# A change to a kernel

A Trainium2 kernel in Tile for eight cores. Each change is traced through the code before it is run; then its result is given, and at the end why.

## The inputs

From the reference program:

~~~python
D_MODEL = 1024
BATCH = 1
SEQ = 2048
DEPTH = 1
CHUNK = 64
LRU_WIDTH = 512
LRU_HEADS = 8
LRU_HEAD_DIM = LRU_WIDTH // LRU_HEADS
LRU_CONV_WIDTH = 4
LRU_C = 8.0
GMLP_WIDTH = 512
GMLP_GROUPS = 4
GMLP_GROUP_DIM = GMLP_WIDTH // GMLP_GROUPS
GMLP_BLOCK = 128
MIX_WIDTH = LRU_WIDTH + GMLP_WIDTH
IN_COLS = 2 * LRU_WIDTH + 2 * GMLP_WIDTH
D_FF = 3 * D_MODEL
FFN_CONV_WIDTH = 3
N_MOD = 6
EPS = 1e-6
kernel_name = "hybrid_rglru_gmlp_convffn_block"
_first_inputs = setup_float32
_narrow_inputs = setup_float32
~~~

The reference program's inputs, by name, type and shape, before any split over the cores:

~~~text
x: bfloat16 [1, 2048, 1024]
c: bfloat16 [1, 1024]
w_ada: bfloat16 [1, 1024, 6144]
b_ada: bfloat16 [1, 6144]
g_mix_pre: bfloat16 [1, 1024]
g_mix_post: bfloat16 [1, 1024]
w_in: bfloat16 [1, 1024, 2048]
conv_w: bfloat16 [1, 4, 512]
conv_b: bfloat16 [1, 512]
w_rgate: bfloat16 [1, 8, 64, 64]
b_rgate: bfloat16 [1, 8, 64]
w_igate: bfloat16 [1, 8, 64, 64]
b_igate: bfloat16 [1, 8, 64]
lru_a: bfloat16 [1, 512]
v_norm_g: bfloat16 [1, 512]
v_norm_b: bfloat16 [1, 512]
w_spatial: bfloat16 [1, 4, 128, 128]
b_spatial: bfloat16 [1, 4, 128]
g_lru_out: bfloat16 [1, 512]
g_gmlp_out: bfloat16 [1, 512]
w_out: bfloat16 [1, 1024, 1024]
g_ffn_pre: bfloat16 [1, 1024]
g_ffn_post: bfloat16 [1, 1024]
w_up: bfloat16 [1, 1024, 6144]
ffn_conv_w: bfloat16 [1, 3, 6144]
ffn_conv_b: bfloat16 [1, 6144]
w_down: bfloat16 [1, 3072, 1024]
~~~

## The kernel

This version passes the check below. Parts that the changes do not touch are left out, as marked.

~~~python
import contextlib
from concourse import bass, mybir
from concourse.libnrt import (
    TRN2_NUM_CORES_PER_NODE,
    PhysicalAddress,
    get_dma_mask_from_physical,
    logical_to_physical_core_id,
)
from concourse.masks import make_identity
AF = mybir.ActivationFunctionType
OP = mybir.AluOpType
F32 = mybir.dt.float32
BF = mybir.dt.bfloat16
AX = mybir.AxisListType
ET = mybir.EngineType
EPS = 1e-6
ALL8 = ("core_a", "core_b", "hbm")
EARLY = 6
def input_shard_spec():
    return {"c": (None, ALL8), "w_ada": (None, ALL8, None)}
def kernel(tc, ins, outs):
    nc = tc.nc
    ins = {k: v[:] for k, v in ins.items()}
    out = outs[0][:][0]
    x = ins["x"][0]
    groups = [list(range(8))]
    w_in, w_out, w_up, w_down = (ins[k][0] for k in ("w_in", "w_out", "w_up", "w_down"))
    w_ada = ins["w_ada"][0]
    sync_dep = mybir.DependencyInfo(mybir.DependencyClass.Sync, mybir.DependencyReason.DATA)
    with (
        tc.sbuf_pool(name="const", bufs=1) as cp,
        tc.sbuf_pool(name="ring", bufs=8) as wp,
        tc.sbuf_pool(name="work", bufs=2) as tp,
        tc.psum_pool(name="ps", bufs=8) as pp,
        contextlib.ExitStack() as stack,
        tc.manual_schedule(engines={ET.PE, ET.Activation, ET.DVE, ET.Pool, ET.SP}),
    ):
        mp = stack.enter_context(tc.sbuf_pool(name="mid", bufs=1))
        def ps(shape=(128, 512), dt=F32):
            return pp.tile(list(shape), dt, tag="ps", name="ps")
        def rows(ap):
            return ap.flatten().rearrange("(r p) -> r p", p=128)
        V, A, P, T = nc.vector, nc.scalar, nc.gpsimd, nc.tensor
        flight = []
        def stream(dst, src, after=None):
            d = nc.sync.dma_start(out=dst, in_=src)
            if len(flight) >= 3:
                tc.add_manual_dep(d.ins, flight[-3], sync_dep, reason="bounded queue")
            if after is not None:
                tc.add_manual_dep(d.ins, after, sync_dep, reason="after a send")
            flight.append(d.ins.name)
        def kmaj(w, c0, after=None, nm="wk"):
            t = wp.tile([128, 8, 512], BF, tag="w", name=nm)
            src = w[:, c0 : c0 + 512].rearrange("(k p) c -> p k c", p=128)
            stream(t[:, 0:4, :], src[:, 0:4, :])
            stream(t[:, 4:8, :], src[:, 4:8, :], after)
            return t
        def rmaj(w, r0, after=None, nm="wr"):
            t = wp.tile([128, 4, 1024], BF, tag="w", name=nm)
            src = w[r0 : r0 + 512, :].rearrange("(k p) c -> p k c", p=128)
            stream(t[:, 0:2, :], src[:, 0:2, :])
            stream(t[:, 2:4, :], src[:, 2:4, :], after)
            return t
        ones = cp.tile([128, 512], BF, name="ones")
# ... lines 65 to 82 stand in the diff
        def rowset(names, eng, nm):
            n = sum(k for _, k in names)
            t = mp.tile([n, 128], BF, name=nm)
            off, pos = {}, 0
            for name, k in names:
                eng.dma_start(out=t[pos : pos + k, :], in_=rows(ins[name]))
                off[name] = pos
                pos += k
            return t, off
        pE, offE = rowset(
            [("b_ada", 48), ("g_mix_pre", 8), ("conv_w", 16), ("conv_b", 4), ("b_rgate", 4), ("b_igate", 4)], P, "pE"
# ... lines 94 to 103 left out
        hall = cp.tile([128, 9, 16], BF, name="hall")
        V.memset(hall[:, 0, :], 0.0)
        wg = []
        for nm in ("w_rgate", "w_igate"):
            t = cp.tile([128, 4, 128], BF, name="bd_" + nm)
            V.memset(t[:], 0.0)
            wg.append(t)
        zeros = mp.tile([128, 256], F32, name="zeros")
        V.memset(zeros[:], 0.0)
        vpid = V.partition_id()
        mask = cp.tile([128, 1], F32, name="mask")
        V.tensor_copy(out=mask[:], in_=mrow[:, bass.ds(vpid, 1)])
        def tiny(nm, n=1, p=128, bufs=2):
            return tp.tile([p, n], F32, tag=nm, name=nm, bufs=bufs)
        def pw(dst, src):
            n = src.shape[-1]
            P.tensor_tensor(out=dst, in0=src, in1=mhalf[: src.shape[0], 0:n], op=OP.pow)
        def keep_busy(n):
            pw_ = ps()
            for _ in range(n):
                T.matmul(pw_[:], lhsT=ones[:, 0:128], rhs=ones[:], start=True, stop=True)
        keep_busy(8)
        cth = cp.tile([128, 1], F32, name="cth")
        A.activation(cth[:], c_t[:], AF.Tanh, scale=0.5)
        chalf = cp.tile([128, 1], F32, name="chalf")
# ... lines 129 to 152 stand in the diff
        s = cp.tile([128, 4], F32, name="s")
        s2 = cp.tile([128, 4], F32, name="s2")
        acc = cp.tile([128, 4], F32, name="acc")
        relu = cp.tile([128, 4], F32, name="relu")
        sp = cp.tile([128, 4], F32, name="sp")
        sp2 = cp.tile([128, 4], F32, name="sp2")
        spm4 = cp.tile([128, 4], F32, name="spm4")
        def softplus():
            yield V.tensor_scalar(out=d[:], in0=e[:], scalar1=2.0, scalar2=None, op0=OP.add)
# ... lines 162 to 165 left out
            for kk in (13, 11, 9, 7, 5, 3):
                yield V.scalar_tensor_tensor(
                    out=acc[:], in0=acc[:], scalar=1.0 / kk, in1=s2[:], op0=OP.add, op1=OP.mult
                )
            yield V.tensor_scalar(
                out=relu[:], in0=la[:], scalar1=-1.0, scalar2=0.0, op0=OP.mult, op1=OP.max
            )
            yield V.scalar_tensor_tensor(out=acc[:], in0=acc[:], scalar=1.0, in1=s[:], op0=OP.add, op1=OP.mult)
            yield V.scalar_tensor_tensor(
                out=sp[:], in0=acc[:], scalar=2.0, in1=relu[:], op0=OP.mult, op1=OP.add
            )
            yield V.tensor_scalar(out=sp2[:], in0=sp[:], scalar1=2.0, scalar2=None, op0=OP.mult)
            yield V.tensor_scalar(out=spm4[:], in0=sp[:], scalar1=-4.0, scalar2=None, op0=OP.mult)
        soft = softplus()
        def step(n):
            for _ in range(n):
                next(soft, None)
        xn = mp.tile([128, 2, 1024], BF, tag="m4b", name="xn")
        scr = tp.tile([128, 1024], BF, tag="scq", name="scq")
# ... lines 185 to 191 stand in the diff
            sa, sb, sc, r = sums[t]
            A.activation(scr[:, 0:512], xb[:, t, 0:512], AF.Square, accum_out=sa[:])
            V.scalar_tensor_tensor(
# ... lines 195 to 216 stand in the diff
        def transp(t):
            for k in range(8):
                T.transpose(bank(k, 4 + t * 128, 132 + t * 128), xn[:, t, k * 128 : (k + 1) * 128], ident[:])
# ... lines 220 to 228 stand in the diff
        step(1)
        V.tensor_tensor(out=sh1[:], in0=sh1[:], in1=colE("b_ada", 0, 16), op=OP.add)
        step(1)
        V.scalar_tensor_tensor(
# ... lines 233 to 259 stand in the diff
        stream(t[:, 0:4, :], src0[:, 0:4, :])
        stream(t[:, 4:8, :], src0[:, 4:8, :], trig0)
        win[0] = t
        for i, nm in enumerate(("w_rgate", "w_igate")):
            wv = ins[nm][0].rearrange("(b two) i j -> two i b j", two=2)
            for h in range(2):
                nc.sync.dma_start(out=wg[i][h * 64 : h * 64 + 64, :, h * 64 : h * 64 + 64], in_=wv[h])
        ada25 = wp.tile([128, 4096], BF, tag="w", name="ada25")
        for h in range(2):
            stream(ada25[:, h * 2048 : h * 2048 + 2048], w_ada[:, 2048 + h * 2048 : 4096 + h * 2048])
        win[3] = kmaj(w_in, 1536, None, "win3")
        win[2] = kmaj(w_in, 1024, None, "win2")
        win[1] = kmaj(w_in, 512, None, "win1")
        wout = {}
        wout[0] = rmaj(w_out, 0, None, "wout0")
        wsp = mp.tile([128, 4, 128], BF, name="wsp")
        P.dma_start(out=wsp[:], in_=ins["w_spatial"][0].rearrange("g i j -> i g j"))
        vnb = mp.tile([128, 512], BF, name="vnb")
        P.dma_start(out=vnb[:], in_=ins["v_norm_b"].broadcast_to([128, 512]))
        bsp = mp.tile([1, 512], BF, name="bsp")
        P.dma_start(out=bsp[:], in_=ins["b_spatial"].rearrange("a g i -> a (g i)"))
        pL, offL = rowset(
            [("g_mix_post", 8), ("g_ffn_pre", 8), ("g_ffn_post", 8), ("g_lru_out", 4), ("g_gmlp_out", 4),
             ("v_norm_g", 4)], P, "pL",
        )
        pb = mp.tile([96, 128], BF, name="pb")
        pc = mp.tile([96, 128], BF, name="pc")
        fcw = rows(ins["ffn_conv_w"])
        P.dma_start(out=pb[:], in_=fcw[0:96, :])
        P.dma_start(out=pc[0:48, :], in_=fcw[96:144, :])
        P.dma_start(out=pc[48:96, :], in_=rows(ins["ffn_conv_b"]))
        av = mp.tile([128, 4, 256], F32, name="av")
        qv = mp.tile([128, 4, 256], F32, name="qv")
        hl = mp.tile([128, 4, 256], F32, name="hl")
        Ac = mp.tile([128, 4, 256], F32, name="Ac")
        carry = cp.tile([128, 2, 4], F32, name="carry")
# ... lines 296 to 302 stand in the diff
                )
        def z_out(b):
            zbs[b] = tp.tile([128, 259], BF, tag="zb", name="zb")
            V.tensor_copy(out=zbs[b][:], in_=pz[b][:])
            V.tensor_scalar(out=zbs[b][:, 0:3], in0=zbs[b][:, 0:3], scalar1=mask[:], scalar2=None, op0=OP.mult)
        def conv_mm(b):
            pxs[b] = ps((128, 256))
            for k in range(4):
                T.matmul(
                    pxs[b][:], lhsT=dconv[:, b, k, :], rhs=zbs[b][:, k : k + 256], start=(k == 0), stop=(k == 3)
                )
        def conv_out(b):
            xcbs[b] = tp.tile([128, 256], BF, tag="xcb", name="xcb", bufs=4)
            V.tensor_scalar(out=xcbs[b][:], in0=pxs[b][:], scalar1=colE("conv_b", b), scalar2=None, op0=OP.add)
        def gates_mm(b):
            pgs[b] = ps((128, 2, 256))
            for i in range(2):
                T.matmul(pgs[b][:, i, :], lhsT=wg[i][:, b, :], rhs=xcbs[b][:], start=True, stop=True)
        def gate_act(b):
            tr = tp.tile([128, 256], F32, tag="tr", name="tr")
            A.activation(tr[:], pgs[b][:, 0, :], AF.Tanh, scale=0.5, bias=hb[:, b : b + 1])
            ti = tp.tile([128, 256], F32, tag="ti", name="ti")
            A.activation(ti[:], pgs[b][:, 1, :], AF.Tanh, scale=0.5, bias=hb[:, 4 + b : 5 + b])
            A.activation(av[:, b, :], tr[:], AF.Exp, scale=spm4[:, b : b + 1], bias=spm4[:, b : b + 1])
            A.activation(qv[:, b, :], tr[:], AF.Tanh, scale=sp2[:, b : b + 1], bias=sp2[:, b : b + 1])
            tis[b] = ti
        def gate_vec(b):
            V.scalar_tensor_tensor(
                out=hl[:, b, :], in0=tis[b][:], scalar=1.0, in1=xcbs[b][:], op0=OP.add, op1=OP.mult
            )
            V.scalar_tensor_tensor(
                out=hl[:, b, :], in0=av[:, b, :], scalar=1.0, in1=hl[:, b, :], op0=OP.add, op1=OP.mult
            )
        def decay_scan(b):
            V.tensor_tensor_scan(
                out=Ac[:, b, :], data0=av[:, b, :], data1=zeros[:], initial=1.0, op0=OP.mult, op1=OP.add
            )
        uT = mp.tile([128, 2, 4, 128], BF, name="uT")
        gT = mp.tile([128, 2, 4, 128], BF, name="gT")
        vn = mp.tile([128, 2, 512], BF, name="vn")
        pv, pu, pg = {}, {}, {}
        def v_mm(t, k0=0, k1=8):
            if k0 == 0:
                pv[t] = ps()
            for k in range(k0, k1):
                T.matmul(
                    pv[t][:], lhsT=hT[:, k, 32 + t * 128 : 160 + t * 128], rhs=win[3][:, k, :],
                    start=(k == 0), stop=(k == 7),
                )
        def c_mm(dst, t, w):
            dst[t] = ps((128, 4, 128))
            for b in range(4):
                for k in range(8):
                    T.matmul(
                        dst[t][:, b, :], lhsT=w[:, k, b * 128 : (b + 1) * 128],
                        rhs=hT[:, k, 32 + t * 128 : 160 + t * 128], start=(k == 0), stop=(k == 7),
                    )
        def colL(name, i=0, n=1):
            return cL[:, offL[name] + i : offL[name] + i + n]
        z_mm(0)
        z_mm(1)
# ... lines 364 to 401 stand in the diff
        wsT = mp.tile([128, 4, 128], BF, name="wsT")
# ... lines 403 to 435 stand in the diff
            A.activation(gv[t][:], pv[t][:], AF.Gelu_apprx_tanh)
            st = tp.tile([128, 6], F32, tag="st", name="st")
            V.bn_stats(out=st[:], in_=gv[t][:])
            mv[t] = tp.tile([128, 2], F32, tag="mv", name="mv")
            V.bn_aggr(out=mv[t][:], in_=st[:])
            ve = tiny("ve")
            V.tensor_scalar(out=ve[:], in0=mv[t][:, 1:2], scalar1=EPS, scalar2=None, op0=OP.add)
            rvs[t] = tiny("rv")
            pw(rvs[t][:], ve[:])
        def v_norm(t):
# ... lines 446 to 462 stand in the diff
            for g in range(4):
                T.matmul(
                    sms[t][:, g, :], lhsT=vn[:, t, g * 128 : (g + 1) * 128], rhs=wsT[:, g, :], start=True, stop=True
                )
        def gmlp(t):
            sm = tp.tile([128, 4, 128], BF, tag="h", name="sm")
            for g in range(4):
                V.scalar_tensor_tensor(
                    out=sm[:, g, :], in0=sms[t][:, g, :], scalar=colL("v_norm_g", g), in1=Tb[:, g, :],
# ... lines 472 to 478 stand in the diff
            for b in range(4):
                V.scalar_tensor_tensor(
                    out=h[:, b, :], in0=Ac[:, b, t * 128 : t * 128 + 128], scalar=hin[:, b : b + 1],
# ... lines 482 to 501 stand in the diff
        def fl(t):
            return t[:].rearrange("p b r -> p (b r)")
# ... lines 504 to 546 stand in the diff
        wo = {}
        def wo_mm(t):
            pss = ps((128, 2))
            banks_ = {}
            for part in range(2):
                for half in range(2):
# ... lines 553 to 559 stand in the diff
                    if half == 0:
                        for b in range(4):
                            T.matmul(
                                pss[:, part : part + 1], lhsT=ysq[:, part * 4 + b, t, :], rhs=ones[:, 0:1],
                                start=(b == 0), stop=(b == 3),
                            )
# ... lines 566 to 572 stand in the diff
                ssy, ry = tiny(f"ssy{part}"), tiny(f"ry{part}")
                V.tensor_scalar(
                    out=ssy[:], in0=pss[:, part : part + 1], scalar1=1.0 / 512, scalar2=EPS, op0=OP.mult, op1=OP.add
                )
                pw(ry[:], ssy[:])
                rys.append(ry)
                if part == 0:
                    for half in range(2):
                        hs = slice(half * 512, (half + 1) * 512)
                        A.activation(yo[:, hs], banks_[0, half][:], AF.Copy, scale=ry[:])
            yield
            for half in range(2):
                hs = slice(half * 512, (half + 1) * 512)
                V.scalar_tensor_tensor(
                    out=yo[:, hs], in0=banks_[1, half][:], scalar=rys[1][:], in1=yo[:, hs], op0=OP.mult, op1=OP.add
                )
# ... lines 589 to 595 stand in the diff
                if half == 0:
                    s1, ro = tiny("s1"), tiny("ro")
                    V.tensor_scalar(
                        out=s1[:], in0=ss[:, 0:1], scalar1=ss[:, 1:2], scalar2=1024 * EPS, op0=OP.add, op1=OP.add
                    )
                    pw(ro[:], s1[:])
            yield
            ss3 = tiny("ss3", 2)
            scq = tp.tile([128, 1024], BF, tag="scq", name="scq")
            for half in range(2):
                hs = slice(half * 512, (half + 1) * 512)
                V.scalar_tensor_tensor(
                    out=x2[:, t, hs], in0=yq[:, hs], scalar=ro[:], in1=xb[:, t, hs], op0=OP.mult, op1=OP.add
                )
                A.activation(scq[:, hs], x2[:, t, hs], AF.Square, accum_out=ss3[:, half : half + 1])
            yield
            s3, r2 = tiny("s3"), tiny("r2")
            V.tensor_scalar(
                out=s3[:], in0=ss3[:, 0:1], scalar1=ss3[:, 1:2], scalar2=1024 * EPS, op0=OP.add, op1=OP.add
            )
            pw(r2[:], s3[:])
# ... lines 617 to 622 left out
            A.activation(xn2[:, t, 512:1024], x2[:, t, 512:1024], AF.Copy, scale=r32[:])
        def h2(t):
            for half in range(2):
                bank_ = ps((128, 4, 128), BF)
                for k in range(4):
                    kk = half * 4 + k
# ... lines 629 to 663 stand in the diff
            m = n - 2
            halves = []
# ... lines 666 to 672 stand in the diff
                    )
                cv = tp.tile([128, 256], F32, tag=f"cv{q}", name="cv")
                A.activation(
                    cv[:, 0:m], pf[:, 2:n], AF.Identity, scale=fcol[:, 96 + fb : 97 + fb],
                    bias=fcol[:, 144 + fb : 145 + fb],
                )
                V.scalar_tensor_tensor(
                    out=cv[:, 0:m], in0=pf[:, 1 : n - 1], scalar=fcol[:, 48 + fb : 49 + fb], in1=cv[:, 0:m],
                    op0=OP.mult, op1=OP.add,
                )
                co = tp.tile([128, 256], BF, tag=f"co{q}", name="co")
                V.scalar_tensor_tensor(
                    out=co[:, 0:m], in0=pf[:, 0:m], scalar=fcol[:, fb : fb + 1], in1=cv[:, 0:m],
                    op0=OP.mult, op1=OP.add,
                )
                halves.append(co)
# ... lines 689 to 695 stand in the diff
        pend = None
        jobs = [(f, 130, 128) for f in range(EARLY)]
        jobs += [(f, 0, 132) for f in range(EARLY)]
        jobs += [(f, 0, 258) for f in range(EARLY, 24)]
        for i, job in enumerate(jobs):
            if i == EARLY:
                h2(0)
                V.tensor_copy(
                    out=h2T[:, :, 30:32],
                    in_=hall[:, bass.ds(vpid, 1), :].rearrange("p r (k c) -> p (r k) c", k=8),
                )
            nxt = ffn(*job)
            if i < EARLY:
                next(n0, None)
# ... lines 710 to 724 stand in the diff
            for c0, n in chunks:
                p_ = ps((128, n))
                for f in range(24):
                    T.matmul(
                        p_[:], lhsT=act[:, f, t * 128 : t * 128 + 128], rhs=wdn[f // 4][:, f % 4, c0 : c0 + n],
                        start=(f == 0), stop=(f == 23),
                    )
                pd.append(p_)
            return pd
        def final(t, pd):
            yo = tp.tile([128, 1024], F32, tag="yo", name="yo")
            ss = tiny("ssf", 3)
            for i, (c0, n) in enumerate(chunks):
                sc_ = tp.tile([128, 512], BF, tag="sc_", name="sc_")
                A.activation(sc_[:, 0:n], pd[i][:], AF.Square, accum_out=ss[:, i : i + 1])
                V.tensor_tensor(out=yo[:, c0 : c0 + n], in0=pd[i][:], in1=G2[:, c0 : c0 + n], op=OP.mult)
                if i == 1:
                    sab = tiny("sab")
                    V.tensor_scalar(
                        out=sab[:], in0=ss[:, 0:1], scalar1=ss[:, 1:2], scalar2=1024 * EPS, op0=OP.add, op1=OP.add
                    )
            s1, ro = tiny("s1"), tiny("ro")
            V.tensor_tensor(out=s1[:], in0=ss[:, 2:3], in1=sab[:], op=OP.add)
            pw(ro[:], s1[:])
            for half in range(2):
                hs = slice(half * 512, (half + 1) * 512)
# ... lines 751 to 785 stand in the diff
~~~

## The check

Each version is built for the chip and then run in the instruction-level simulator with its race detector on. The run must end, and the outputs must be finite and agree with the reference within bounds. A version can fail by a data race, a semaphore race, a deadlock, NaN or inf, wrong values, a read of memory that it has not written, or a refusal by the build. The simulator fills memory that was never written with NaN and refuses most reads of bytes that still belong to an earlier tile. Tile gives a tile its slot at its first write; tiles of one tag take their slots in the order in which the code first writes them, while other ready work may be reordered; a deadlock over slots is found when the kernel is built.

## Change 1, to the kernel above

~~~diff
--- before.py
+++ after.py
@@ -65,18 +65,36 @@
         V.memset(ones[:], 1.0)
         dum = cp.tile([128, 1], F32, name="dum")
         A.activation(dum[:], ones[:, 0:1], AF.Tanh)
+        parts, everys = [], []
+        for i, n in enumerate((16, 32)):
+            parts.append(cp.tile([128, n], F32, name=f"part{i}"))
+            everys.append(cp.tile([128, 8, n], F32, name=f"every{i}"))
+        class Gather:
+            def __init__(self, dst, name):
+                self.dst = dst
+                self.ctx = tc.collective(replica_groups=groups, shared_outs=[dst], sems=1, stream=name)
+                self.cc = self.ctx.__enter__()
+            def send(self, src):
+                cc = self.cc
+                (recv,) = cc.sems
+                inc = cc.remote_dma_broadcast_einops(self.dst, src, remote_sem=recv, repeat="R p f -> S p R f")
+                trig = cc.last_trigger
+                cc.wait_inc(recv, inc, acquire=[self.dst])
+                self.ctx.__exit__(None, None, None)
+                return getattr(trig, "ins", trig).name
+        x_mod0 = Gather(everys[0][:], "mod0")
         c_t = cp.tile([128, 1], BF, name="c_t")
         nc.sync.dma_start(out=c_t[:], in_=ins["c"].rearrange("a p -> p a"))
         ada01 = mp.tile([128, 2048], BF, tag="m4a", name="ada01")
         for h in range(2):
             nc.sync.dma_start(out=ada01[:, h * 1024 : h * 1024 + 1024], in_=w_ada[:, h * 1024 : h * 1024 + 1024])
-        apid = A.partition_id()
+        la = cp.tile([128, 4], BF, name="la")
         xb = cp.tile([128, 2, 1024], BF, name="xb")
         xh = mp.tile([4, 1024], BF, name="xh")
-        A.dma_start(out=xh[:], in_=x[bass.ds((apid * 256 + 2044) % 2048, 4), :])
+        spid = nc.sync.partition_id()
+        nc.sync.dma_start(out=xh[:], in_=x[bass.ds((spid * 256 + 2044) % 2048, 4), :])
         for t in (1, 0):
-            A.dma_start(out=xb[:, t, :], in_=x[bass.ds(apid * 256 + t * 128, 128), :])
-        la = cp.tile([128, 4], BF, name="la")
+            nc.sync.dma_start(out=xb[:, t, :], in_=x[bass.ds(spid * 256 + t * 128, 128), :])
         nc.sync.dma_start(out=la[:], in_=ins["lru_a"][0].rearrange("(b p) -> p b", p=128))
         ident = cp.tile([128, 128], BF, name="ident")
         make_identity(nc, ident[:])
@@ -129,24 +147,14 @@
         V.tensor_scalar(out=chalf[:], in0=c_t[:], scalar1=0.5, scalar2=None, op0=OP.mult)
         cact = cp.tile([128, 1], BF, name="cact")
         V.scalar_tensor_tensor(out=cact[:], in0=cth[:], scalar=1.0, in1=chalf[:], op0=OP.add, op1=OP.mult)
-        parts, everys = [], []
-        for i, n in enumerate((16, 32)):
-            parts.append(cp.tile([128, n], F32, name=f"part{i}"))
-            everys.append(cp.tile([128, 8, n], F32, name=f"every{i}"))
         def mod_mm(pm, src, b0, b1):
             for b in range(b0, b1):
                 T.matmul(pm[:, b : b + 1], lhsT=src[:, b * 128 : (b + 1) * 128], rhs=cact[:], start=True, stop=True)
-        def allgather(dst, src, stream_):
-            with tc.collective(replica_groups=groups, shared_outs=[dst], sems=1, stream=stream_) as cc:
-                (recv,) = cc.sems
-                inc = cc.remote_dma_broadcast_einops(dst, src, remote_sem=recv, repeat="R p f -> S p R f")
-                trig = cc.last_trigger
-                cc.wait_inc(recv, inc, acquire=[dst])
-            return getattr(trig, "ins", trig).name
         pm0 = ps((128, 16))
         mod_mm(pm0, ada01, 0, 16)
         V.tensor_copy(out=parts[0][:], in_=pm0[:, 0:16])
-        trig0 = allgather(everys[0][:], parts[0][:], "mod0")
+        trig0 = x_mod0.send(parts[0][:])
+        x_mod1 = Gather(everys[1][:], "mod1")
         ab = cp.tile([128, 4], F32, name="ab")
         e = cp.tile([128, 4], F32, name="e")
         d = cp.tile([128, 4], F32, name="d")
@@ -185,7 +193,7 @@
         xhs = mp.tile([4, 1024], BF, name="xhs")
         sah, sch, rh = tiny("sah"), tiny("sch"), tiny("rh")
         A.activation(xhs[:], xh[:], AF.Square, accum_out=sah[0:4])
-        keep_busy(5)
+        keep_busy(6)
         rx = {}
         sums = {t: (tiny("sa"), tiny("sb"), tiny("sc"), tiny("r")) for t in (1, 0)}
         for t in (1, 0):
@@ -195,22 +203,22 @@
                 out=scr[:, 512:1024], in0=xb[:, t, 512:1024], scalar=1.0, in1=xb[:, t, 512:1024],
                 op0=OP.mult, op1=OP.mult, accum_out=sb[:],
             )
-            V.tensor_scalar(out=sc[:], in0=sb[:], scalar1=sa[:], scalar2=1024 * EPS, op0=OP.add, op1=OP.add)
-            pw(r[:], sc[:])
-            rx[t] = r
             if t == 1:
                 V.tensor_scalar(out=sch[0:4], in0=sah[0:4], scalar1=1024 * EPS, scalar2=None, op0=OP.add)
                 pw(rh[0:4], sch[0:4])
                 A.activation(ab[:], la[:], AF.Abs)
-        A.activation(e[:], ab[:], AF.Exp, scale=-1.0)
+                A.activation(e[:], ab[:], AF.Exp, scale=-1.0)
+            V.tensor_scalar(out=sc[:], in0=sb[:], scalar1=sa[:], scalar2=1024 * EPS, op0=OP.add, op1=OP.add)
+            pw(r[:], sc[:])
+            rx[t] = r
+        V.tensor_scalar(out=xn[:, 1, :], in0=xb[:, 1, :], scalar1=rx[1][:], scalar2=32.0, op0=OP.mult, op1=OP.mult)
+        V.tensor_scalar(out=xhs[:], in0=xh[:], scalar1=rh[0:4], scalar2=32.0, op0=OP.mult, op1=OP.mult)
         cE = cp.tile([128, 84], F32, name="cE")
         ptE = ps((128, 84), BF)
         T.transpose(ptE[:], pE[:], ident[0:84, 0:84])
         V.tensor_copy(out=cE[:], in_=ptE[:])
         def colE(name, i=0, n=1):
             return cE[:, offE[name] + i : offE[name] + i + n]
-        V.tensor_scalar(out=xn[:, 1, :], in0=xb[:, 1, :], scalar1=rx[1][:], scalar2=32.0, op0=OP.mult, op1=OP.mult)
-        V.tensor_scalar(out=xhs[:], in0=xh[:], scalar1=rh[0:4], scalar2=32.0, op0=OP.mult, op1=OP.mult)
         banks = [ps((128, 3, 260), BF) for _ in range(3)]
         def bank(k, lo, hi):
             return banks[k // 3][:, k % 3, lo:hi]
@@ -220,9 +228,14 @@
         transp(1)
         for k in range(8):
             T.transpose(bank(k, 0, 4), xhs[:, k * 128 : (k + 1) * 128], ident[0:4, 0:4])
-        keep_busy(2)
         V.tensor_scalar(out=xn[:, 0, :], in0=xb[:, 0, :], scalar1=rx[0][:], scalar2=32.0, op0=OP.mult, op1=OP.mult)
         transp(0)
+        step(2)
+        dconv = mp.tile([128, 4, 4, 128], BF, name="dconv")
+        def diag(b):
+            for k in range(4):
+                A.activation(dconv[:, b, k, :], ident[:], AF.Copy, scale=colE("conv_w", 4 * k + b))
+        diag(0)
         S1 = cp.tile([128, 8], F32, name="S1")
         sh1 = cp.tile([128, 16], F32, name="sh1")
         V.tensor_reduce(out=sh1[:], in_=everys[0][:].rearrange("p r f -> p f r"), axis=AX.X, op=OP.add)
@@ -233,27 +246,19 @@
             out=S1[:], in0=sh1[:, 8:16], scalar=1.0, in1=colE("g_mix_pre", 0, 8), op0=OP.add, op1=OP.mult
         )
         hT = mp.tile([128, 8, 288], BF, name="hT")
-        def modulate(dst, src, k, S, sh):
-            if k % 2 == 0:
+        def modulate(eng, dst, src, k, S, sh):
+            if eng is V:
                 V.tensor_scalar(
                     out=dst, in0=src, scalar1=S[:, k : k + 1], scalar2=sh[:, k : k + 1], op0=OP.mult, op1=OP.add
                 )
             else:
                 A.activation(dst, src, AF.Identity, scale=S[:, k : k + 1], bias=sh[:, k : k + 1])
-        for k in range(8):
-            modulate(hT[:, k, 28:288], bank(k, 0, 260), k, S1, sh1)
+        KORD = (0, 3, 1, 4, 2, 5, 6, 7)
+        for k in KORD:
+            modulate(A if k // 3 == 1 else V, hT[:, k, 28:288], bank(k, 0, 260), k, S1, sh1)
         hb = cp.tile([128, 8], F32, name="hb")
         V.tensor_scalar(out=hb[:], in0=colE("b_rgate", 0, 8), scalar1=0.5, scalar2=None, op0=OP.mult)
-        cwb = cp.tile([128, 16], BF, name="cwb")
-        V.tensor_copy(out=cwb[:], in_=colE("conv_w", 0, 16))
-        dconv = mp.tile([128, 4, 4, 128], BF, name="dconv")
-        def diag(b):
-            V.tensor_tensor(
-                out=dconv[:, b], in0=ident[:].unsqueeze(1).broadcast_to([128, 4, 128]),
-                in1=cwb[:].rearrange("p (k b) -> p b k", b=4)[:, b].unsqueeze(2).broadcast_to([128, 4, 128]),
-                op=OP.mult,
-            )
-        diag(0)
+        diag(1)
         win = {}
         t = wp.tile([128, 8, 512], BF, tag="w", name="win0")
         src0 = w_in[:, 0:512].rearrange("(k p) c -> p k c", p=128)
@@ -296,7 +301,7 @@
         pz, zbs, pxs, xcbs, pgs, tis = {}, {}, {}, {}, {}, {}
         def z_mm(b):
             pz[b] = ps((128, 259))
-            for k in range(8):
+            for k in KORD:
                 T.matmul(
                     pz[b][:], lhsT=win[0][:, k, b * 128 : (b + 1) * 128], rhs=hT[:, k, 29:288],
                     start=(k == 0), stop=(k == 7),
@@ -364,38 +369,43 @@
         z_out(0)
         step(2)
         conv_mm(0)
+        diag(2)
         z_mm(2)
         conv_out(0)
         z_out(1)
-        diag(1)
+        step(2)
         gates_mm(0)
         conv_mm(1)
-        step(12)
+        diag(3)
+        step(4)
         gate_act(0)
         z_mm(3)
         conv_out(1)
+        step(1)
         z_out(2)
-        diag(2)
+        step(20)
         gates_mm(1)
         conv_mm(2)
-        gate_vec(0)
         gate_act(1)
         conv_out(2)
+        gate_vec(0)
         z_out(3)
-        diag(3)
         pm1 = ps((128, 32))
         mod_mm(pm1, ada25, 0, 16)
         gates_mm(2)
         conv_mm(3)
-        decay_scan(0)
+        conv_out(3)
         gate_vec(1)
-        conv_out(3)
         gate_act(2)
         mod_mm(pm1, ada25, 16, 32)
         gates_mm(3)
         gate_act(3)
         V.tensor_copy(out=parts[1][:], in_=pm1[:, 0:32])
-        allgather(everys[1][:], parts[1][:], "mod1")
+        x_mod1.send(parts[1][:])
+        call = cp.tile([128, 8, 8], F32, name="call")
+        x_carry = Gather(call[:], "carry")
+        decay_scan(0)
+        gate_vec(2)
         cL = cp.tile([128, 36], F32, name="cL")
         ptL = ps((128, 36), BF)
         T.transpose(ptL[:], pL[:], ident[0:36, 0:36])
@@ -403,33 +413,71 @@
         ptW = ps((128, 4, 128), BF)
         for g in range(4):
             T.transpose(ptW[:, g, :], wsp[:, g, :], ident[:])
-        decay_scan(1)
-        gate_vec(2)
         V.tensor_copy(out=cL[:], in_=ptL[:])
         V.tensor_copy(out=wsT[:], in_=ptW[:])
         V.memset(wsT[64:128, :, 0:64], 0.0)
         v_mm(1)
+        fcol = cp.tile([128, 192], F32, name="fcol")
+        pt = ps((128, 192), BF)
+        T.transpose(pt[:, 0:96], pb[:], ident[0:96, 0:96])
+        T.transpose(pt[:, 96:192], pc[:], ident[0:96, 0:96])
+        decay_scan(1)
         decay_scan(2)
         gate_vec(3)
         decay_scan(3)
+        V.tensor_copy(out=carry[:, 0, :], in_=Ac[:, :, 255])
+        md = cp.tile([128, 32], F32, name="md")
+        V.tensor_reduce(out=md[:], in_=everys[1][:].rearrange("p r f -> p f r"), axis=AX.X, op=OP.add)
         Tb = mp.tile([128, 4, 128], F32, name="Tb")
         pT = ps((128, 4, 128))
         for g in range(4):
             T.matmul(pT[:, g, :], lhsT=vnb[:, g * 128 : (g + 1) * 128], rhs=wsT[:, g, :], start=True, stop=False)
             T.matmul(pT[:, g, :], lhsT=ones[0:1, 0:128], rhs=bsp[:, g * 128 : (g + 1) * 128], start=False, stop=True)
-        V.tensor_copy(out=Tb[:], in_=pT[:])
-        V.tensor_copy(out=carry[:, 0, :], in_=Ac[:, :, 255])
+        V.tensor_tensor(out=md[:], in0=md[:], in1=colE("b_ada", 16, 32), op=OP.add)
+        S2 = cp.tile([128, 8], F32, name="S2")
+        V.scalar_tensor_tensor(
+            out=S2[:], in0=md[:, 16:24], scalar=1.0, in1=colL("g_ffn_pre", 0, 8), op0=OP.add, op1=OP.mult
+        )
+        sh2 = md[:, 8:16]
+        gcs = {}
+        for nm, lo in (("g_mix_post", 0), ("g_ffn_post", 24)):
+            gcs[nm] = cp.tile([128, 8], BF, name="gc" + nm)
+            V.scalar_tensor_tensor(
+                out=gcs[nm][:], in0=md[:, lo : lo + 8], scalar=32.0, in1=colL(nm, 0, 8), op0=OP.mult, op1=OP.mult
+            )
+        def gate_rows(nm):
+            G = cp.tile([128, 1024], BF, name="G" + nm)
+            for half in range(2):
+                pG = ps()
+                for k in range(4):
+                    kk = half * 4 + k
+                    T.matmul(
+                        pG[:, k * 128 : (k + 1) * 128], lhsT=gcs[nm][:, kk : kk + 1].broadcast_to([128, 128]),
+                        rhs=ident[:], start=True, stop=True,
+                    )
+                A.copy(G[:, half * 512 : (half + 1) * 512], pG[:])
+            return G
         c_mm(pu, 1, win[2])
-        c_mm(pg, 1, win[1])
         for b in range(0, 4, 2):
             A.activation(qv[:, b : b + 2, :], qv[:, b : b + 2, :], AF.Sqrt, scale=0.25)
-        for b in range(4):
+        def bx(b):
             V.tensor_tensor(out=hl[:, b, :], in0=hl[:, b, :], in1=qv[:, b, :], op=OP.mult)
+        def state_scan(b):
             V.tensor_tensor_scan(
                 out=hl[:, b, :], data0=av[:, b, :], data1=hl[:, b, :], initial=0.0, op0=OP.mult, op1=OP.add
             )
+        bx(0)
+        bx(1)
+        state_scan(0)
+        bx(2)
+        state_scan(1)
+        bx(3)
+        state_scan(2)
+        state_scan(3)
         V.tensor_copy(out=carry[:, 1, :], in_=hl[:, :, 255])
-        call = cp.tile([128, 8, 8], F32, name="call")
+        A.copy(Tb[:], pT[:])
+        A.copy(fcol[:], pt[:])
+        c_mm(pg, 1, win[1])
         gv, mv, rvs = {}, {}, {}
         def v_stats(t):
             gv[t] = tp.tile([128, 512], F32, tag="gv", name="gv")
@@ -446,17 +494,9 @@
             V.tensor_scalar(
                 out=vn[:, t, :], in0=gv[t][:], scalar1=mv[t][:, 0:1], scalar2=rvs[t][:], op0=OP.subtract, op1=OP.mult
             )
-        ug, gg = {}, {}
         yb = mp.tile([128, 8, 2, 128], BF, tag="m4b", name="yb")
-        yg = mp.tile([128, 8, 2, 128], BF, name="yg")
         ysq = mp.tile([128, 8, 2, 128], BF, tag="m4a", name="ysq")
         hin = cp.tile([128, 4], F32, name="hin")
-        def g_scale(dst, src, t, name, nm):
-            dst[t] = tp.tile([128, 4, 128], BF, tag=nm, name=nm, bufs=1)
-            for b in range(4):
-                V.tensor_scalar(
-                    out=dst[t][:, b, :], in0=src[:, t, b, :], scalar1=colL(name, b), scalar2=None, op0=OP.mult
-                )
         sms = {}
         def gmlp_mm(t):
             sms[t] = ps((128, 4, 128))
@@ -472,7 +512,6 @@
                     op0=OP.mult, op1=OP.add,
                 )
             V.tensor_tensor(out=yb[:, 4:8, t, :], in0=sm[:], in1=uT[:, t], op=OP.mult)
-            V.tensor_tensor(out=yg[:, 4:8, t, :], in0=sm[:], in1=ug[t][:], op=OP.mult)
             A.activation(ysq[:, 4:8, t, :], yb[:, 4:8, t, :], AF.Square)
         def lru_out(t):
             h = tp.tile([128, 4, 128], BF, tag="h", name="h")
@@ -482,20 +521,29 @@
                     in1=hl[:, b, t * 128 : t * 128 + 128], op0=OP.mult, op1=OP.add,
                 )
             V.tensor_tensor(out=yb[:, 0:4, t, :], in0=h[:], in1=gT[:, t], op=OP.mult)
-            V.tensor_tensor(out=yg[:, 0:4, t, :], in0=h[:], in1=gg[t][:], op=OP.mult)
             A.activation(ysq[:, 0:4, t, :], yb[:, 0:4, t, :], AF.Square)
-        trigc = allgather(call[:], carry[:].rearrange("p a b -> p (a b)"), "carry")
+        trigc = x_carry.send(carry[:].rearrange("p a b -> p (a b)"))
+        hall_ = Gather(hall[:, 1:9, :], "halo")
         wout[1] = rmaj(w_out, 512, trigc, "wout1")
         wup = {}
         for j in range(6):
             for q in range(2):
                 wup[j, q] = kmaj(w_up, q * 3072 + j * 512, None, "wup")
         wdn = [rmaj(w_down, j * 512, None, "wdn") for j in range(6)]
+        def row_scale(eng, part, b):
+            g = colL(("g_lru_out", "g_gmlp_out")[part], b)
+            if eng is V:
+                V.tensor_scalar(out=wout[part][:, b, :], in0=wout[part][:, b, :], scalar1=g, scalar2=None, op0=OP.mult)
+            else:
+                A.activation(wout[part][:, b, :], wout[part][:, b, :], AF.Copy, scale=g)
         v_stats(1)
+        row_scale(A, 0, 0)
+        row_scale(A, 0, 1)
         A.activation(gT[:, 1], pg[1][:], AF.Gelu_apprx_tanh)
         A.activation(uT[:, 1], pu[1][:], AF.Gelu_apprx_tanh)
-        g_scale(gg, gT, 1, "g_lru_out", "gg")
-        v_norm(1)
+        G1 = gate_rows("g_mix_post")
+        row_scale(V, 0, 2)
+        row_scale(V, 0, 3)
         cS = cp.tile([128, 4, 9], F32, name="cS")
         V.tensor_copy(out=cA[:, :, 1:9], in_=call[:, :, 0:4].rearrange("p r b -> p b r"))
         V.tensor_copy(out=cH[:, :, 1:9], in_=call[:, :, 4:8].rearrange("p r b -> p b r"))
@@ -504,43 +552,17 @@
         V.tensor_tensor_scan(out=fl(cS), data0=fl(cA), data1=fl(cH), initial=0.0, op0=OP.mult, op1=OP.add)
         V.tensor_copy(out=hin[:].unsqueeze(2), in_=cS[:, :, bass.ds(vpid, 1)])
         v_mm(0)
+        lru_out(1)
+        v_norm(1)
+        row_scale(V, 1, 0)
+        row_scale(V, 1, 1)
+        row_scale(A, 1, 2)
+        row_scale(A, 1, 3)
+        c_mm(pu, 0, win[2])
         gmlp_mm(1)
-        lru_out(1)
-        g_scale(ug, uT, 1, "g_gmlp_out", "ug")
         gmlp(1)
-        c_mm(pu, 0, win[2])
         v_stats(0)
         A.activation(uT[:, 0], pu[0][:], AF.Gelu_apprx_tanh)
-        md = cp.tile([128, 32], F32, name="md")
-        V.tensor_reduce(out=md[:], in_=everys[1][:].rearrange("p r f -> p f r"), axis=AX.X, op=OP.add)
-        V.tensor_tensor(out=md[:], in0=md[:], in1=colE("b_ada", 16, 32), op=OP.add)
-        S2 = cp.tile([128, 8], F32, name="S2")
-        V.scalar_tensor_tensor(
-            out=S2[:], in0=md[:, 16:24], scalar=1.0, in1=colL("g_ffn_pre", 0, 8), op0=OP.add, op1=OP.mult
-        )
-        sh2 = md[:, 8:16]
-        def gate_cols(nm, lo):
-            gc = cp.tile([128, 8], F32, name="gc" + nm)
-            V.tensor_tensor(out=gc[:], in0=md[:, lo : lo + 8], in1=colL(nm, 0, 8), op=OP.mult)
-            dgs = []
-            for k in range(8):
-                dg = tp.tile([128, 128], BF, tag="dg", name="dg", bufs=8)
-                V.tensor_scalar(
-                    out=dg[:], in0=ident[:], scalar1=gc[:, k : k + 1], scalar2=32.0, op0=OP.mult, op1=OP.mult
-                )
-                dgs.append(dg)
-            return dgs
-        def gate_rows(nm, dgs):
-            G = cp.tile([128, 1024], BF, name="G" + nm)
-            for half in range(2):
-                pG = ps()
-                for k in range(4):
-                    T.matmul(
-                        pG[:, k * 128 : (k + 1) * 128], lhsT=ones[:, 0:128], rhs=dgs[half * 4 + k][:],
-                        start=True, stop=True,
-                    )
-                A.copy(G[:, half * 512 : (half + 1) * 512], pG[:])
-            return G
         x2 = cp.tile([128, 2, 1024], F32, name="x2")
         xn2 = cp.tile([128, 2, 1024], BF, name="xn2")
         h2T = cp.tile([128, 8, 288], BF, name="h2T")
@@ -553,7 +575,7 @@
                     p_ = ps()
                     for b in range(4):
                         T.matmul(
-                            p_[:], lhsT=yg[:, part * 4 + b, t, :],
+                            p_[:], lhsT=yb[:, part * 4 + b, t, :],
                             rhs=wout[part][:, b, half * 512 : half * 512 + 512], start=(b == 0), stop=(b == 3),
                         )
                     banks_[part, half] = p_
@@ -566,7 +588,7 @@
             wo[t] = (pss, banks_)
         def wo_norm(t, G):
             pss, banks_ = wo[t]
-            yo = tp.tile([128, 1024], F32, tag="yo", name="yo")
+            yo = tp.tile([128, 1024], BF, tag="yob", name="yo")
             ss = tiny("ss", 2)
             rys = []
             for part in range(2):
@@ -589,7 +611,7 @@
                 sc_ = tp.tile([128, 512], BF, tag="sc_", name="sc_")
                 A.activation(sc_[:], yo[:, hs], AF.Square, accum_out=ss[:, half : half + 1])
             yield
-            yq = tp.tile([128, 1024], F32, tag="yq", name="yq", bufs=1)
+            yq = tp.tile([128, 1024], BF, tag="yq", name="yq")
             for half in range(2):
                 hs = slice(half * 512, (half + 1) * 512)
                 V.tensor_tensor(out=yq[:, hs], in0=yo[:, hs], in1=G[:, hs], op=OP.mult)
@@ -629,35 +651,26 @@
                     T.transpose(bank_[:, k, :], xn2[:, t, kk * 128 : (kk + 1) * 128], ident[:])
                 for k in range(4):
                     kk = half * 4 + k
-                    modulate(h2T[:, kk, 32 + t * 128 : 160 + t * 128], bank_[:, k, :], kk, S2, sh2)
+                    modulate((V, A)[half], h2T[:, kk, 32 + t * 128 : 160 + t * 128], bank_[:, k, :], kk, S2, sh2)
         wo_mm(1)
-        dg1 = gate_cols("g_mix_post", 0)
-        v_norm(0)
-        gmlp_mm(0)
-        G1 = gate_rows("g_mix_post", dg1)
-        g_scale(ug, uT, 0, "g_gmlp_out", "ug")
         n1 = wo_norm(1, G1)
         next(n1)
         c_mm(pg, 0, win[1])
+        v_norm(0)
+        gmlp_mm(0)
+        next(n1)
+        A.activation(gT[:, 0], pg[0][:], AF.Gelu_apprx_tanh)
         gmlp(0)
         next(n1)
-        A.activation(gT[:, 0], pg[0][:], AF.Gelu_apprx_tanh)
-        next(n1)
-        g_scale(gg, gT, 0, "g_lru_out", "gg")
         lru_out(0)
         next(n1)
         wo_mm(0)
         next(n1)
-        fcol = cp.tile([128, 192], F32, name="fcol")
-        pt = ps((128, 192), BF)
-        T.transpose(pt[:, 0:96], pb[:], ident[0:96, 0:96])
-        T.transpose(pt[:, 96:192], pc[:], ident[0:96, 0:96])
-        V.tensor_copy(out=fcol[:], in_=pt[:])
         next(n1, None)
         h2(1)
         hs_ = cp.tile([128, 8, 2], BF, name="hs_")
         V.tensor_copy(out=hs_[:], in_=h2T[:, :, 286:288])
-        allgather(hall[:, 1:9, :], hs_[:].rearrange("p a b -> p (a b)"), "halo")
+        hall_.send(hs_[:].rearrange("p a b -> p (a b)"))
         n0 = wo_norm(0, G1)
         act = cp.tile([128, 24, 256], BF, name="act")
         def ffn(f, c0, n):
@@ -666,7 +679,7 @@
             for q in range(2):
                 fb = q * 24 + f
                 pf = ps((128, n))
-                for k in range(8):
+                for k in (0, 4, 1, 5, 2, 6, 3, 7):
                     T.matmul(
                         pf[:], lhsT=wup[f // 4, q][:, k, (f % 4) * 128 : (f % 4 + 1) * 128],
                         rhs=h2T[:, k, 30 + c0 : 30 + c0 + n], start=(k == 0), stop=(k == 7),
@@ -689,7 +702,7 @@
             def finish():
                 ge = tp.tile([128, 256], BF, tag="ge", name="ge")
                 A.activation(ge[:, 0:m], halves[0][:, 0:m], AF.Gelu_apprx_tanh)
-                V.tensor_tensor(
+                (P if n > 132 else V).tensor_tensor(
                     out=act[:, f, c0 : c0 + m], in0=ge[:, 0:m], in1=halves[1][:, 0:m], op=OP.mult
                 )
             return finish
@@ -710,15 +723,16 @@
             if pend:
                 pend()
             pend = nxt
-            if i == EARLY + 12:
-                dg2 = gate_cols("g_ffn_post", 24)
-            if i == EARLY + 15:
-                G2 = gate_rows("g_ffn_post", dg2)
+            if i == EARLY + 4:
+                stack.close()
+                lp = stack.enter_context(tc.sbuf_pool(name="late", bufs=1, reuse_waits="tile"))
+                gats = [
+                    [lp.tile([128, n_, 1024], BF, name=f"gat{t}_{k}") for k, n_ in enumerate((3, 1, 1, 1, 1))]
+                    for t in range(2)
+                ]
+                fo = lp.tile([128, 2, 1024], BF, name="fo")
+                G2 = gate_rows("g_ffn_post")
         pend()
-        stack.close()
-        lp = stack.enter_context(tc.sbuf_pool(name="late", bufs=1, reuse_waits="tile"))
-        gat = lp.tile([128, 7, 2, 1024], BF, name="gat")
-        fo = lp.tile([128, 2, 1024], BF, name="fo")
         chunks = [(0, 512), (512, 256), (768, 256)]
         def down(t):
             pd = []
@@ -751,35 +765,40 @@
                 V.scalar_tensor_tensor(
                     out=fo[:, t, hs], in0=yo[:, hs], scalar=ro[:], in1=x2[:, t, hs], op0=OP.mult, op1=OP.add
                 )
-        def gather(t):
+        def open_gather(t):
+            ctx = tc.collective(
+                replica_groups=groups, shared_outs=[g_[:] for g_ in gats[t]], sems=5, stream=f"gather{t}"
+            )
+            return ctx, ctx.__enter__()
+        def gather(t, ctx, cc):
             ov = out.rearrange("(r t p) d -> t p r d", r=8, p=128)[t]
-            with tc.collective(
-                replica_groups=groups, shared_outs=[gat[:, :, t, :]], sems=5, stream=f"gather{t}"
-            ) as cc:
-                for arm in tc.SwitchCoreId([ET.Pool, ET.SP], n=512):
-                    rank = arm.logical % 8
-                    if rank == 0:
-                        nc.sync.dma_start(out=ov[:, 0, :], in_=fo[:, t, :])
-                        cc.wait_entry_barrier(synchronizes=[gat[:, :, t, :]])
-                        cc.wait_inc(cc.sems[0], 3 * 8, acquire=[gat[:, 0:3, t, :]])
-                        for i in range(4):
-                            cc.wait_inc(cc.sems[1 + i], 8, acquire=[gat[:, 3 + i, t, :]])
-                        nc.sync.dma_start(out=ov[:, 1:4, :], in_=gat[:, 0:3, t, :])
-                        for i in range(4):
-                            nc.sync.dma_start(out=ov[:, 4 + i, :], in_=gat[:, 3 + i, t, :])
-                    else:
-                        phys0 = logical_to_physical_core_id(
-                            (arm.logical - rank) % TRN2_NUM_CORES_PER_NODE, arm.node_id_4, trn_type="TRN2"
-                        )
-                        mask_ = get_dma_mask_from_physical(arm.pa.phys, phys0)
-                        eng = [e_ for e_ in range(16) if mask_ >> e_ & 1]
-                        assert len(eng) >= 8
-                        pa0 = PhysicalAddress.from_phys(phys0, node_id=arm.node_id_4)
-                        cc.remote_dma(
-                            gat[:, rank - 1, t, :], fo[:, t, :], remote_sem=cc.sems[max(0, rank - 3)], pid=pa0.pnc,
-                            routing_id=pa0.rid, dma_engine_mask=sum(1 << e_ for e_ in eng[:8]),
-                        )
+            for arm in tc.SwitchCoreId([ET.Pool, ET.SP], n=512):
+                rank = arm.logical % 8
+                if rank == 0:
+                    nc.sync.dma_start(out=ov[:, 0, :], in_=fo[:, t, :])
+                    cc.wait_entry_barrier(synchronizes=[g_[:] for g_ in gats[t]])
+                    r0 = 1
+                    for i, g_ in enumerate(gats[t]):
+                        n_ = 3 if i == 0 else 1
+                        cc.wait_inc(cc.sems[i], 8 * n_, acquire=[g_[:]])
+                        nc.sync.dma_start(out=ov[:, r0 : r0 + n_, :], in_=g_[:])
+                        r0 += n_
+                else:
+                    phys0 = logical_to_physical_core_id(
+                        (arm.logical - rank) % TRN2_NUM_CORES_PER_NODE, arm.node_id_4, trn_type="TRN2"
+                    )
+                    mask_ = get_dma_mask_from_physical(arm.pa.phys, phys0)
+                    eng = [e_ for e_ in range(16) if mask_ >> e_ & 1]
+                    assert len(eng) >= 8
+                    pa0 = PhysicalAddress.from_phys(phys0, node_id=arm.node_id_4)
+                    i = max(0, rank - 3)
+                    cc.remote_dma(
+                        gats[t][i][:, rank - 1 if i == 0 else 0, :], fo[:, t, :], remote_sem=cc.sems[i],
+                        pid=pa0.pnc, routing_id=pa0.rid, dma_engine_mask=sum(1 << e_ for e_ in eng[:8]),
+                    )
+            ctx.__exit__(None, None, None)
         for t in range(2):
+            opened = open_gather(t)
             pd = down(t)
             final(t, pd)
-            gather(t)
+            gather(t, *opened)
~~~

### Trace

1. Hunks in order.
 - Setup: `parts`/`everys` move up, class `Gather` splits opening from `send`, the x loads move from the Activation queue to SP, and `la` moves up.
 - Mod gather: `allgather` becomes `x_mod0.send`, and `x_mod1` opens. One receive semaphore each.
 - Norm: `keep_busy(6)`; `e`, `xn` and `xhs` are reordered.
 - Transposes: `keep_busy(2)` goes; `step(2)`, `dconv` and `diag(0)` on ScalarE come in.
 - `modulate` takes an engine, `KORD` sets the k order, `cwb` goes.
 - Schedule: `diag`, `step`, `gate_act`, `gate_vec` and `decay_scan` are reordered, and `x_carry` opens early.
 - Middle: `fcol`, `md`, `S2`, `gcs`, `gate_rows` move up; `bx`/`state_scan` are split.
 - `yg`, `ug`, `gg` go; `row_scale` scales `wout` in place; `hall_` opens early.
 - `wo_norm`: `yo` becomes BF under tag `yob`, `yq` BF with two slots.
 - FFN: new k order, product on GpSimd for n > 132, `stack.close()` and the `late` pool at `i == EARLY + 4`.
 - Final gather: `gat` becomes ten tiles, opened before `down(t)`.

2. Openings of collectives. The order is mod0 open, mod0 send, mod1 open, mod1 send, carry open, carry send, halo open, halo send. No two are open together. The destinations `everys[0]`, `everys[1]`, `call` and `hall[:, 1:9, :]` have no local access between open and send; `V.memset(hall[:, 0, :], 0.0)` touches row 0 only. Nothing against the change here.

3. K order. `KORD = (0, 3, 1, 4, 2, 5, 6, 7)` begins with 0 and ends with 7, so `start=(k == 0)` and `stop=(k == 7)` still fall on the first and last matmul. The FFN order (0, 4, 1, 5, 2, 6, 3, 7) does too. `A if k // 3 == 1 else V` gives k = 3, 4, 5 to ScalarE, which is all of bank tile 1, so the engines read different bank tiles. Closed.

4. The softplus generator. `step(n)` calls `next(soft, None)` n times, and each `next` issues work up to one `yield`. The yields printed are: `d` (1), then whatever lines 162 to 165 hold, six from `for kk in (13, 11, 9, 7, 5, 3)`, then `relu`, `acc`, `sp`, `sp2`, `spm4` (five). That is 12 plus k, with k the yields in those four left-out lines. They must supply `s`, `s2` and the initial `acc`, all consumed by the loop. One yield per line makes k = 4 and a total of 16.

5. Does the passing code agree with 16? Its steps before `gate_act(0)` are `step(1)`, `step(1)`, `step(2)` and `step(12)`, which add to 16. The last item, `spm4`, is then issued exactly before `gate_act(0)`. The count agrees with k = 4.

6. Steps in the new code before `gate_act(0)`:
 - `step(2)` after `transp(0)`: 2.
 - The two unchanged `step(1)` calls around the `sh1` add: 4.
 - `step(2)` after `z_out(0)`: 6.
 - `step(2)` after `z_out(1)`: 8.
 - `step(4)` after `diag(3)`: 12.
 
 Then come `gate_act(0)`, `step(1)` after `conv_out(1)`, and `step(20)` after `z_out(2)`. The text between `transp` and this place is all printed or in the diff, so no other step is hidden there.

7. What has been issued after 12? With k = 4: `d`, the four, the six loop trips (11 in all), then `relu` (12). Not yet issued are the final `acc`, `sp`, `sp2` and `spm4`. With k as low as 1, `spm4` is item 13 and still missing; only k = 0 would bring it in, which would need the four lines to build `s`, `s2` and `acc` without one yield, against the count in step 5.

8. What does `gate_act(0)` read? `A.activation(av[:, b, :], tr[:], AF.Exp, scale=spm4[:, b : b + 1], bias=spm4[:, b : b + 1])` and `A.activation(qv[:, b, :], tr[:], AF.Tanh, scale=sp2[:, b : b + 1], bias=sp2[:, b : b + 1])`. `spm4` and `sp2` are allocated once in `const` and their only writers are the last two yields. Both reads therefore precede the first write in the code. Could a dependency make the ScalarE read wait for the later VectorE write? Dependencies follow traced order: at the read there is no earlier writer, so a later write is ordered after the read, not before it. The engines also keep written order under `manual_schedule`. The read meets bytes never written, or a tile that has no slot yet. This is a failure on every schedule.

9. Slots around it. Tag `ti` has two: `gate_act(2)` needs `gate_vec(0)` and `gate_act(3)` needs `gate_vec(1)`, both written earlier. `zb` has two: `z_out(2)` follows `conv_mm(0)` and `z_out(3)` follows `conv_mm(1)`. No cycle.

10. PSUM tiles. After the carry opening the live set reaches `pv[1]`, `pu[1]`, `pg[1]`, with `pt` and `pT` released by the two `A.copy` calls before `pg[1]`. `wo_mm` holds five; `pg[0]` and `sms[0]` make seven. Before the first FFN job, `wo_mm(0)` holds five, and `h2(1)`'s two are read by its own `modulate` calls. Eight suffice.

11. `gate_rows`: a stationary operand that broadcasts `gcs` against `ident` gives out[m, n] = gcs[n], as wanted. The Trainium skill's TensorE page gives a column-step range for fast weight load that includes 0. `gcs` is written after `md` and `cL`.

12. `row_scale`: part 0 rows 0, 1 on ScalarE and 2, 3 on VectorE; part 1 rows 0, 1 on VectorE and 2, 3 on ScalarE. All eight come before `wo_mm(1)`, and partition p of block b carries gain b·128 + p. The values agree with the removed `yg`.

13. FFN product on GpSimd: `ge`, `halves[1]` and `act` are all SBUF, as the Trainium skill's PSUM page requires, since GpSimd cannot reach PSUM.

14. `stack.close()` at `i == EARLY + 4`: the later readers use, among others, `act`, `h2T`, `fcol`, `gcs`, `ident` and `x2`, all in `const`, and none uses a tile of `mid`. The gats total 2·7·2 KiB = 28 KiB and `fo` 4 KiB, the same as before. Rank 1 to 3 use tile 0 with `8 * 3`, ranks 4 to 7 one tile each with 8; the counts match.

15. Weighing. The one fault found is certain and early: the first `gate_act` consumes `sp2` and `spm4` four generator items too soon. NaN would be the consequence if the read were let through, but the unwritten read itself comes first. The forecast is a refusal of a read of memory never written.

Verdict before the run: it reads memory that it has not written, or goes out of bounds (chance of passing: 4 in 100).

### Result

The version read memory that it had not written, or went out of bounds.

~~~text
concourse.bass_interp.WorkerFailure: Worker process crashed during simulation: 1 (exit code 1), 2 (exit code 1), 3 (exit code 1), 4 (exit code 1), 5 (exit code 1), 6 (exit code 1), 7 (exit code 1)
Worker 1 raised RuntimeError: Attempt to read data for sbuf tensor spm4_216 (id: 40) accessed memory that's uninitialized
(The other workers' errors are in this exception's `raised`, and on stderr.)
~~~

## Trying a fix

Steps 6 to 8 of the trace found this fault. The uninitialized `spm4_216` in worker 1's line is `spm4`, read by `gate_act(0)` after only 12 softplus items. The repair must supply the 16 that the passing kernel issued there, so `step(4)` after `diag(3)` becomes `step(8)`, and the reordered gates stay in place.

~~~diff
--- before.py
+++ after.py
@@ -378,5 +378,5 @@
         conv_mm(1)
         diag(3)
-        step(4)
+        step(8)
         gate_act(0)
         z_mm(3)
~~~

The steps before `gate_act(0)` now add to 2 + 1 + 1 + 2 + 2 + 8 = 16, as in the passing kernel, so `sp2` and `spm4` are written before they are read. Later steps meet an exhausted generator, which `next(soft, None)` allows. No tile or slot is added. The run stopped early, so the in-place `wout` scaling, the BF intermediates, the early `stack.close()` and the split gathers remain unproven; the trace found nothing against them. Chance of passing: 77 in 100.

The patched version passed the check.

The run confirms that the patch cures the fault, though it was not run on a chip. "Must supply the 16" is too strong: the read needs 12 + k pulls, and k is 1 to 4, so 16 is the safe bound. The cost is the spacing: k VectorE items move ahead of `conv_out(1)`, all but the first of them ahead of `z_out(2)` as well (the change already had that one before it), and `step(1)` and `step(20)` find nothing left. No other hunk was tested alone.

## Why change 1 failed

Outside a loop, a read traced before its own core's write of its operand cannot be fed by that write: Tile's dependencies follow the order in which the code issues instructions. `softplus()` issues one only when `step` pulls it. Before the change, 1 + 1 + 2 + 12 pulls protected `gate_act(0)`.

A chip would be harmed too (not run): by the code, ScalarE would take whatever bytes lie in the last item's tile, and in `sp2` too if k is at least 2, as scale and bias for block 0.

The trace in hindsight. The forecast was right. Steps 6 to 8 decided it: 2 + 2 + 2 + 2 + 4 = 12 pulls, against a last item numbered 12 + k. Step 15's "consumes `sp2` and `spm4` four generator items too soon" is false for `sp2`: with k = 4 it is item 15, three beyond 12; `spm4` is four beyond. Steps 4, 5 and 7 rest on the left-out lines, and so does step 8 for `sp2`, which would be written within 12 pulls if k were 1. Step 4's "all consumed by the loop" is false for `s`: the loop reads `acc` and `s2`, and the printed reader of `s` is the `acc` line after the loop. Step 5's "issued exactly before `gate_act(0)`" is a guess: 16 pulls show only k of at most 4, so step 7's "against the count in step 5" does not rule out k = 0. The failing run settles that k is not 0 and that the read came before the write. The patched version, which keeps the openings, slots and GpSimd product of steps 2 to 14, supports closing those.

To carry over. When a change re-spaces `step(n)` calls that pull a generator of instructions, add up the pulls before each consumer and compare them with the position of the yield that writes its operand.
